# A change to a kernel

A Trainium2 kernel in raw Bass. Each change is traced through the code before it is run; then its result is given, and at the end why.

## The inputs

From the reference program:

~~~python
D_MODEL = 2048
BATCH = 1
SEQ = 512
DEPTH = 1
DEC_BATCH = 8
DEC_SEQ = 4
PAST_LEN = 4096
PAGE_SIZE = 128
D_MIX = D_MODEL
D_A = D_MIX // 2
D_B = D_MIX - D_A
HEAD_A = 64
H_A = D_A // HEAD_A
R_W = D_A // 16
R_A = D_A // 16
R_G = D_A // 8
C_A = 3 * D_A + R_W + R_A + R_G
C_TOT = C_A + 2 * D_B
RWKV_SPLITS = (D_A, 2 * D_A, 3 * D_A, 3 * D_A + R_W, 3 * D_A + R_W + R_A)
N_LRU_BLOCKS = 16
LRU_BW = D_B // N_LRU_BLOCKS
CONV_W = 4
C_LRU = 8.0
P_HEADS = 8
N_KEYS = 128
N_EXPERTS = N_KEYS * N_KEYS
TOPK = 16
D_Q = 256
D_QH = D_Q // 2
PEER_BLOCK = 128
LN_EPS = 1e-5
GN_EPS = 64e-5
ALPHA = (2 * DEPTH) ** 0.25
BETA = (8 * DEPTH) ** -0.25
kernel_name = 'hymba_rwkv7_rglru_peer_decoder_step'
~~~

The reference program's inputs, by name, type and shape:

~~~text
x_prompt: float32 [1, 512, 2048]
x_sample: float32 [8, 4, 2048]
c_prompt: float32 [1, 2048]
c_sample: float32 [8, 2048]
state_shift: float32 [1, 8, 2048]
state_wkv: float32 [1, 8, 16, 64, 64]
state_lru: float32 [1, 8, 1024]
state_conv: float32 [1, 8, 3, 1024]
w_ada: float32 [1, 2048, 12288]
b_ada: float32 [1, 12288]
w_in: float32 [1, 2048, 5376]
mu_shift: float32 [1, 3328]
w0: float32 [1, 1024]
w_w2: float32 [1, 64, 1024]
a0: float32 [1, 1024]
w_a2: float32 [1, 64, 1024]
w_g2: float32 [1, 128, 1024]
k_k: float32 [1, 1024]
k_a: float32 [1, 1024]
r_k: float32 [1, 16, 64]
lnx_w: float32 [1, 1024]
lnx_b: float32 [1, 1024]
conv_w: float32 [1, 4, 1024]
conv_b: float32 [1, 1024]
w_gate_a: float32 [1, 16, 64, 64]
b_gate_a: float32 [1, 1024]
w_gate_i: float32 [1, 16, 64, 64]
b_gate_i: float32 [1, 1024]
lru_lambda: float32 [1, 1024]
w_out: float32 [1, 2048, 2048]
ln1_w: float32 [1, 2048]
ln1_b: float32 [1, 2048]
w_q: float32 [1, 2048, 2048]
sub_keys: float32 [1, 2, 128, 128]
peer_u: float32 [1, 16384, 2048]
peer_v: float32 [1, 16384, 2048]
ln2_w: float32 [1, 2048]
ln2_b: float32 [1, 2048]
~~~

## The kernel

This version passes the check below. Parts that the changes do not touch are left out, as marked.

~~~python
import concourse.bass as bass
from concourse import mybir
from concourse.alu_op_type import AluOpType as ALU
from contextlib import ExitStack
F32 = mybir.dt.float32
F32R = mybir.dt.float32r
U32 = mybir.dt.uint32
I32 = mybir.dt.int32
ACT = mybir.ActivationFunctionType
AX = mybir.AxisListType
P = 128
D = 2048
KT = D // P
SEQ = 512
NB, NS = 8, 4
T = SEQ + NB * NS
# ... lines 17 to 30 left out
NK = 128
HEADS, TOPK = 8, 16
JG = 8
NG = NK // JG
TD = 384
NR4 = NB * NS
# ... lines 37 to 42 left out
ALPHA = 2.0 ** 0.25
# ... lines 44 to 68 left out
def bcast(ap, axis, n):
    v = ap.unsqueeze(axis)
    shape = list(v.shape)
    shape[axis] = n
    return v.broadcast_to(shape)
class Mem:
    used = []
    def __init__(self, nc, stack, tag):
        self.nc, self.stack, self.tag = nc, stack, tag
    def sb(self, name, shape, dt=F32):
        return self.stack.enter_context(self.nc.sbuf_tensor(f"{self.tag}_{name}", shape, dt))
    def sem(self, name):
        s = self.stack.enter_context(self.nc.semaphore(f"{self.tag}_{name}"))
        Mem.used.append(s)
        return s
    def sems(self, name, n):
        return [self.sem(f"{name}{i}") for i in range(n)]
def run(phase, nc, io, g):
    with ExitStack() as stack:
        Mem.used = []
# ... lines 89 to 94 left out
def phase_ada(nc, io, g, stack):
    m = Mem(nc, stack, "ada")
    PS, RING, HT, MOD, PARAM, CS, BADA = (g[x] for x in ("PS", "RING", "HT", "MOD", "PARAM", "CS", "BADA"))
    IDENT, SEL = g["IDENT"], g["SEL"]
    XT = m.sb("XT", [P, KT, T])
# ... lines 100 to 103 left out
    c_in, x_in, b_in, out_sem = m.sem("c_in"), m.sem("x_in"), m.sem("b_in"), m.sem("out")
    w_in = m.sems("w_in", 4)
    (tile_done, sig_ready, cs_ready, bank_free, rows_ready, turned, turned_free, ident_ready, h_ready) = (m.sem(x) for x in (
        "tile_done sig_ready cs_ready bank_free rows_ready turned turned_free ident_ready h_ready").split())
    with nc.Block() as block:
        @block.sync
        def _(sp):
# ... lines 111 to 114 left out
            sp.dma_start(XT[:], io["xT"]).then_inc(x_in, 16)
            sp.dma_start(SHT[:], io["shiftT"]).then_inc(x_in, 16)
            sp.dma_start(PARAM[:], io["par"]).then_inc(x_in, 16)
# ... lines 118 to 125 left out
        def _(act):
# ... lines 127 to 129 left out
            act.sem_inc(bank_free, 2)
            with act.Fori(0, ADA_H // 8) as i:
                for b in range(2):
                    act.wait_ge(tile_done, 8 * i + 4 * b + 4)
                    nc.scalar.activation(MR[:, b, :], PS[:, b, :], ACT.Copy).then_inc(rows_ready, 1)
                    act.drain().then_inc(bank_free, 1)
# ... lines 136 to 148 left out
        def _(pe):
            def group(i, b):
                pe.wait_ge(bank_free, 2 * i + b + 1)
# ... lines 152 to 177 left out
        def _(dve):
# ... lines 179 to 182 left out
            dve.wait_ge(x_in, 48)
            nc.vector.tensor_copy(HT[:, :, SEQ:TP].rearrange("p k (b s) -> p k b s", s=NS + 1)[:, :, :, 0], SHT[:])
            with dve.Fori(0, ADA_H // 8) as i:
                for b in range(2):
                    dve.wait_ge(turned, 2 * i + b + 1)
                    at = bass.ds(8 * i + 4 * b, 4)
                    nc.vector.tensor_tensor(MOD[:, at, :], PS[:, 2 + b, 0:36].rearrange("p (c b) -> p c b", b=9),
                                            bcast(BADA[:, at], 2, 9), ALU.add).then_inc(turned_free, 1)
# ... lines 191 to 197 left out
            xs = XT[:, :, SEQ:T].rearrange("p k (b s) -> p k b s", s=NS)
# ... lines 199 to 203 left out
            nc.vector.tensor_copy(SHO[:, :, 1:9],
                                  HT[:, :, SEQ:TP].rearrange("p k (b s) -> p k b s", s=NS + 1)[:, :, :, NS]).then_inc(h_ready, 1)
def phase_lru(nc, io, g, stack):
    m = Mem(nc, stack, "lru")
    PS, RING, HT, PARAM, LR = g["PS"], g["RING"], g["HT"], g["PARAM"], g["LR"]
    IDENT, BD, MASK, LM, SM, EPSG = (g[x] for x in ("IDENT", "BD", "MASK", "LM", "SM", "EPSG"))
# ... lines 210 to 225 left out
    st_in, out_sem, y_out = m.sem("st_in"), m.sem("out"), g["LRU_OUT"]
    w_in = m.sems("w_in", 4)
    wg_in = m.sems("wg_in", 2)
# ... lines 229 to 231 left out
    (slot_used, wg_used, lr_mm, lr_ev, lr_shift, px_done, pg_done, px_free, pg_free, xp_ready, xc_ready,
     gates_done, gates_free, sig_ready, a_ready, q_ready, s_ready, ge_ready, tile_done, y_ready, iota_ready,
     sp_a, sp_b, sp_c) = (m.sem(x) for x in names)
    y_free, cleared = m.sem("y_free"), m.sem("cleared")
    N0 = 24
    with nc.Block() as block:
        def load_gates(sp, i, slot):
            for blk in range(2):
                rows = slice(64 * blk, 64 * blk + 64)
                sp.dma_start(WG[rows, slot, :, rows], io["w_gate"][i][rows]).then_inc(wg_in[slot], 16)
        @block.sync
        def _(sp):
# ... lines 244 to 249 left out
            sp.wait_ge(cleared, 1)
# ... lines 251 to 314 left out
        def _(act):
            act.wait_ge(cleared, 1)
            for k in range(2):
                act.wait_ge(lr_mm, k + 1)
                nc.scalar.activation(halves(PT[:, k, 1:W1]), PS[:, 2 * k:2 * k + 2, 0:TPH], ACT.Copy).then_inc(lr_ev, 1)
# ... lines 320 to 326 left out
            nc.scalar.activation(SPL[:, 1], SPL[:, 0], ACT.Exp, scale=-1.0).then_inc(sp_b, 1)
            act.wait_ge(sp_a, 2)
            nc.scalar.activation(SPL[:, 3], SPL[:, 2], ACT.Ln).then_inc(sp_b, 1)
            def x_branch(i, par):
# ... lines 331 to 333 left out
                nc.scalar.activation(XP[:, par, 3 + SEQ:].rearrange("p (b s) -> p b s", s=7)[:, :, 3:7],
                                     samples5(PS[:, 1, PB:TPH]), ACT.Copy).then_inc(xp_ready, 1)
# ... lines 336 to 344 left out
            def tile(i, par, last=False):
# ... lines 346 to 352 left out
                nc.scalar.activation(TT[:], RG[:], ACT.Tanh, scale=g["SP8"][:, 0, bass.ds(i, 1)]).then_inc(a_ready, 1)
                nc.scalar.activation(AA[:], RG[:], ACT.Exp, scale=g["SP8"][:, 1, bass.ds(i, 1)]).then_inc(a_ready, 1)
# ... lines 355 to 368 left out
        def _(pool):
# ... lines 370 to 373 left out
            with pool.Fori(0, 8) as i:
                pool.wait_ge(y_ready, i + 1)
                pool.dma_start(io["mix"][8 + i], YB[:]).then_inc(y_out, 16)
                pool.wait_ge(y_out, 16 * i + 16)
                pool.sem_inc(y_free, 1)
        @block.vector
        def _(dve):
# ... lines 381 to 389 left out
            dve.drain().then_inc(cleared, 1)
# ... lines 391 to 449 left out
            def tile(i, par):
# ... lines 451 to 468 left out
                dve.wait_ge(a_ready, 2 * i + 1)
# ... lines 470 to 480 left out
                dve.wait_ge(a_ready, 2 * i + 2)
# ... lines 482 to 502 left out
def phase_rwkv(nc, io, g, stack):
    m = Mem(nc, stack, "rw")
    PS, RING, HT, PARAM, LR = g["PS"], g["RING"], g["HT"], g["PARAM"], g["LR"]
    IDENT, BD, MASK, LM, SM, EPSG = (g[x] for x in ("IDENT", "BD", "MASK", "LM", "SM", "EPSG"))
    MOD, CS, BADA, SEL = g["MOD"], g["CS"], g["BADA"], g["SEL"]
# ... lines 508 to 531 left out
    w_in = m.sems("w_in", 3)
    wlr_in = m.sem("wlr_in")
    si_in, so_out, sp_out, y_out = (g[x] for x in ("SI_IN", "SO_OUT", "SP_OUT", "RW_OUT"))
    MR = m.sb("MR", [P, 3 * P])
    ada_in, ada_used, mr_ready, turned, mod_read = (m.sem(x) for x in "ada_in ada_used mr_ready turned mod_read".split())
    (cleared, slot_used, proj_done, proj_ev, gk_free, banks_idle, act_rows, rows_used, sq_ready, ss_done, ss_ready,
# ... lines 538 to 540 left out
     sd_ready, post_done, mix_free, so_ready, so_free, sp_ready, sp_free) = (m.sem(x) for x in (
# ... lines 542 to 548 left out
    LEVELS = (5, 5, 2)
# ... lines 550 to 561 left out
    with nc.Block() as block:
# ... lines 563 to 614 left out
        def evacuate(act, i):
            A = nc.scalar.activation
            w0, a0 = (PARAM[:, bass.ds(i + PAR[n], 1)] for n in ("w0", "a0"))
            for which in range(6):
# ... lines 619 to 625 left out
                else:
                    A(dst, src, ACT.Copy).then_inc(proj_ev, 1)
            act.drain()
            A(WD[:, 1:W1], WD[:, 1:W1], ACT.Exp, scale=-EXP_HALF).then_inc(rows_in, 1)
# ... lines 630 to 652 left out
        def pe_step(pe, i, step):
# ... lines 654 to 681 left out
            last = LEVELS[step] - 1
# ... lines 683 to 721 left out
            for x in range(2):
                pe.wait_ge(x_ready, 2 * u + (x + 1))
                pe.wait_ge(t_ready, n0 + (2 * last + x + 1))
# ... lines 725 to 807 left out
        def act_step(act, i, step):
# ... lines 809 to 815 left out
            for x in range(2):
                act.wait_ge(x_done, 2 * u + (x + 1))
                A(AXX[:, 2 * x:2 * x + 2, 1, :], PS[:, 4 + x, 0:P].rearrange("p (h c) -> p h c", h=2),
                  ACT.Copy).then_inc(x_ready, 1)
            for lv in range(1, LEVELS[step]):
                for x in range(2):
                    act.wait_ge(z_done, per_level(i, step, 0) + (2 * lv + x + 1))
                    A(ZS[:, 2 * x:2 * x + 2], PS[:, 2 * x, 0:256].rearrange("p (h c) -> p h c", h=2),
                      ACT.Copy).then_inc(z_ready, 1)
            for x in range(2):
                act.wait_ge(aw_done, 2 * u + (x + 1))
                A(AW[:, x].rearrange("p k h c -> p h k c"),
                  PS[:, 4 + x, 0:256].rearrange("p (h k c) -> p h k c", h=2, k=2), ACT.Copy).then_inc(aw_ready, 1)
            act.wait_ge(ada_used, ADA_PAIR * i + (3 * step + MODS[step]))
            A(MR[:, 0:P * MODS[step]], PS[:, 6, 0:P * MODS[step]], ACT.Copy).then_inc(mr_ready, 1)
            if step:
                act.wait_ge(yt_ready, u)
            for x in range(2):
                act.wait_ge(r2_ready, 2 * u + (x + 1))
                A(Y0[:, x], PS[:, 4 + x, 384:512], ACT.Copy).then_inc(y0_ready, 1)
        @block.scalar
        def _(act):
            A = nc.scalar.activation
            act.wait_ge(cleared, 1)
            evacuate(act, 0)
            def pair(i, ahead):
                act.wait_ge(act_rows, i + 1)
                A(SQ[:, 1:W1], KX[:, 1:W1], ACT.Square, scale=PARAM[:, bass.ds(i + PAR["k_k"], 1)]).then_inc(sq_ready, 1)
# ... lines 844 to 853 left out
                A(SQ[:, 0:T], YC[:], ACT.Square).then_inc(ysq_ready, 1)
# ... lines 855 to 861 left out
        def _(pool):
            G = nc.gpsimd
            pool.wait_ge(cleared, 1)
# ... lines 865 to 869 left out
            def pair(i, ahead):
# ... lines 871 to 908 left out
                pool.dma_start(io["mix"][i], YT[:]).then_inc(y_out, 16)
                pool.wait_ge(y_out, 16 * i + 16)
# ... lines 911 to 914 left out
        def prep(dve, i):
# ... lines 916 to 932 left out
            dve.wait_ge(ss_done, i + 1)
# ... lines 934 to 969 left out
        def dve_step(dve, i, step):
# ... lines 971 to 986 left out
            last = LEVELS[step] - 1
# ... lines 988 to 1041 left out
        def dve_modulation(dve, i, step):
# ... lines 1043 to 1045 left out
            nc.vector.tensor_tensor(MOD[:, at, :], PS[:, 6, 3 * P:3 * P + 9 * n].rearrange("p (c b) -> p c b", b=9),
                                    bcast(BADA[:, at], 2, 9), ALU.add).then_inc(mod_read, 1)
# ... lines 1048 to 1080 left out
        def _(dve):
# ... lines 1082 to 1086 left out
            dve.drain().then_inc(cleared, 1)
# ... lines 1088 to 1101 left out
class Norm:
    def __init__(self, nc, m, g, X, wname, bname):
# ... lines 1104 to 1107 left out
        (self.ones_ready, self.mean_done, self.xc_ready, self.sq_ready, self.sq_used, self.sd_ready, self.scaled,
         self.normed) = (m.sem("n_" + x) for x in (
# ... lines 1110 to 1113 left out
    def mean(self, pe, x_ready, kt, first, last):
        pe.wait_ge(x_ready, kt + 1)
        for half in range(2):
            mm = self.nc.tensor.matmul(self.g["PS"][:, 4 + half, 0:TH], self.ONES[:],
                                       self.X[:, bass.ds(kt, 1), TH * half:TH * half + TH].rearrange("p k t -> p (k t)"),
                                       start=first, stop=last)
# ... lines 1120 to 1122 left out
        for kt in range(KT):
            pe.wait_ge(self.sq_ready, kt + 1)
            for half in range(2):
                mm = self.nc.tensor.matmul(self.g["PS"][:, 6 + half, 0:TH], self.ONES[:],
                                           self.SQ[:, kt % 2, TH * half:TH * half + TH],
                                           start=(kt == 0), stop=(kt == KT - 1))
# ... lines 1129 to 1131 left out
        for kt in range(KT):
# ... lines 1133 to 1139 left out
        for kt in range(KT):
# ... lines 1141 to 1143 left out
    def vector(self, dve):
        V, PARAM = self.nc.vector, self.g["PARAM"]
        dve.wait_ge(self.mean_done, 1)
        V.tensor_copy(self.MN[:, 0].rearrange("p (h n) -> p h n", h=2), self.g["PS"][:, 4:6, 0:TH])
        dve.drain()
        for kt in range(KT):
# ... lines 1150 to 1153 left out
        for kt in range(KT):
# ... lines 1155 to 1157 left out
def phase_out(nc, io, g, stack):
    m = Mem(nc, stack, "out")
    PS, MOD, XT, IDENT, XS, XR = g["PS"], g["MOD"], g["XT"], g["IDENT"], g["XS"], g["XR"]
# ... lines 1161 to 1165 left out
    w_in, mix_in = g["W_IN"], m.sems("mix_in", 4)
    (x_in, tile_done, x_ready, bank_free, mh_ready, ml_ready, hi_ready, lo_ready, h2_ready, h2_high, h2_low, xs_done,
     x_out) = (m.sem(x) for x in (
        "x_in tile_done x_ready bank_free mh_ready ml_ready hi_ready lo_ready h2_ready h2_high h2_low xs_done "
        "x_out").split())
    with nc.Block() as block:
        @block.sync
        def _(sp):
# ... lines 1174 to 1182 left out
            sp.dma_start(XT[:], io["xT"]).then_inc(x_in, 16)
            with sp.Fori(0, 7) as i:
                for k in range(2):
                    sp.wait_ge(lo_ready, 2 * i + k + 1)
                    sp.dma_start(WR[:, k, :], io["w_out"][2 * i + (k + 2)]).then_inc(w_in[k], 16)
            for k in range(2):
                sp.wait_ge(lo_ready, KT - 1 + k)
                sp.dma_start(WR[:, k, :], io["w_q"][k]).then_inc(w_in[k], 16)
            for q in range(4):
                sp.wait_ge(norm.normed, 4 * q + 4)
                sp.dma_start(io["x1"][:, 4 * q:4 * q + 4, :], XT[:, 4 * q:4 * q + 4, :]).then_inc(x_out, 16)
            sp.wait_ge(x_out, 64)
        @block.tensor
        def _(pe):
            def tile(i, k, first=False):
                pe.wait_ge(bank_free, 4 * i + k + 1)
                pe.wait_ge(lo_ready, 4 * i + k + 1)
# ... lines 1200 to 1227 left out
        def _(act):
            A = nc.scalar.activation
            def high(k):
                A(r32(WH[:, k % 2]), WR[:, k % 2], ACT.Copy).then_inc(hi_ready, 1)
            act.wait_ge(w_in[0], 16)
            high(0)
            for q in range(4):
                act.wait_ge(mix_in[q], 16)
                A(r32(MH[:, 4 * q:4 * q + 4]), MIX[:, q % 2], ACT.Copy).then_inc(mh_ready, 1)
# ... lines 1237 to 1244 left out
            for kt in range(KT):
                act.wait_ge(h2_ready, kt + 1)
                A(r32(MH[:, kt]), TMP[:, kt % 4], ACT.Copy).then_inc(h2_high, 1)
# ... lines 1248 to 1257 left out
        def _(dve):
            V = nc.vector
            dve.sem_inc(bank_free, 2)
            norm.start(dve)
            def low(i, k):
                dve.wait_ge(hi_ready, 4 * i + k + 1)
                V.tensor_tensor(r32(WL[:, k % 2]), WR[:, k % 2], WH[:, k % 2], ALU.subtract).then_inc(lo_ready, 1)
# ... lines 1265 to 1270 left out
            dve.wait_ge(x_in, 16)
            def group(i, last):
                for k in range(4):
                    ct = 4 * i + k
                    tmp = TMP[:, k % 2]
                    ps = PS[:, 2 * (k % 2):2 * (k % 2) + 2, :]
                    gate = MOD[:, bass.ds(ct + 2 * KT, 1), :].rearrange("p c b -> p (c b)")
# ... lines 1278 to 1282 left out
                    dve.drain().then_inc(bank_free, 1)
                    x = XT[:, bass.ds(ct, 1), :].rearrange("p c t -> p (c t)")
                    V.scalar_tensor_tensor(x, x, ALPHA, tmp, ALU.mult, ALU.add).then_inc(x_ready, 1)
                    if not (last and k >= 2):
# ... lines 1287 to 1292 left out
            for kt in range(KT):
# ... lines 1294 to 1297 left out
                scale, shift = MOD[:, 4 * KT + kt], MOD[:, 3 * KT + kt]
                dve.wait_ge(norm.normed, kt + 1)
                V.tensor_scalar(tmp[:, 0:SEQ], XT[:, kt, 0:SEQ], scale[:, 0:1], shift[:, 0:1], ALU.mult, ALU.add)
                V.tensor_tensor(samples4(tmp[:, SEQ:T]), samples4(XT[:, kt, SEQ:T]), bcast(scale[:, 1:9], 2, NS), ALU.mult)
                dve.drain()
                V.tensor_tensor(samples4(tmp[:, SEQ:T]), samples4(tmp[:, SEQ:T]), bcast(shift[:, 1:9], 2, NS), ALU.add)
                dve.drain().then_inc(h2_ready, 1)
GATE_BATCH = 4
GATES = TD // GATE_BATCH
# ... lines 1307 to 1309 left out
def dots_of(n):
    each = NK - UA
    return range(PICKS * (n - UA) // each, PICKS * (n - UA + 1) // each)
def phase_up(nc, io, g, stack):
    m = Mem(nc, stack, "up")
    PS, IDENT, XS, XR, CF, EI = (g[x] for x in ("PS", "IDENT", "XS", "XR", "CF", "EI"))
    WR, WH, WL, HH, HL = (g[x] for x in ("WR", "WH", "WL", "HH", "HL"))
    ZB = m.sb("ZB", [P, 2, TD])
    RT = m.sb("RT", [P, 3, TD])
    EG = m.sb("EG", [P, NT, 3, P])
    ZS = m.sb("ZS", [P, PICKS])
    IOTA = m.sb("IOTA", [P, NK])
    with ExitStack() as early:
        r = Mem(nc, early, "rt")
        KEYS = r.sb("KEYS", [P, 2, NK])
        QT = r.sb("QT", [P, 2, NT * P])
        SC = r.sb("SC", [P, 4, 2, NT, NK])
# ... lines 1327 to 1338 left out
    OH = m.sb("OH", [P, 2, 2, GATE_BATCH, NK])
    STG = m.sb("STG", [P, 2, NG, 16, JG])
    UR = m.sb("UR", [P, DOT_RING, D])
    w_in, w_base = g["W_IN"], 8 * KT
    (keys_in, used, bank_free, q_ready, sc_done, sc_free, sc_ready, iota_ready, ex_in, ex_ready, eg_ready, rt_ready,
     rt_read, hi_ready, lo_pool, lo_dve, oh_ready, tab_done, tab_free, ur_free,
     dots_done, zs_ready) = (m.sem(x) for x in (
        "keys_in used bank_free q_ready sc_done sc_free sc_ready iota_ready ex_in ex_ready eg_ready rt_ready "
        "rt_read hi_ready lo_pool lo_dve oh_ready tab_done tab_free ur_free "
        "dots_done zs_ready").split())
    z_out, stored, u_in = m.sems("z_out", 2), m.sems("stored", 2), g["U_GOT"]
    NP = NQ + UA
    with nc.Block() as block:
        @block.sync
        def _(sp):
# ... lines 1354 to 1359 left out
            for i in range(2, NQ + NK):
                free(i - 2)
                sp.dma_start(WR[:, i % 2, :], io["w_q"][i] if i < NQ else io["peer_u"][i - NQ]).then_inc(w_in[i % 2], 16)
            for i in range(2):
                free(NQ + NK - 2 + i)
                sp.dma_start(WR[:, i % 2, :], io["peer_v"][i]).then_inc(w_in[i % 2], 16)
        @block.tensor
        def _(pe):
            def query(i):
                pe.wait_ge(bank_free, i + 1)
# ... lines 1370 to 1375 left out
                mm.then_inc(used, 1)
# ... lines 1377 to 1383 left out
            def u_tile(par, lo_sem, lo_value, free_value):
                pe.wait_ge(bank_free, free_value)
                pe.wait_ge(lo_sem, lo_value)
                for kt in range(KT):
                    at = slice(P * kt, P * kt + P)
                    mm = product(nc, PS[:, 2 * par, 0:TD], WH[:, par, at], WL[:, par, at],
                                 HH[:, kt, 0:TD], HL[:, kt, 0:TD], kt == 0, kt == KT - 1)
                mm.then_inc(used, 1)
            def tables(slot, oh, value, free_value):
                pe.wait_ge(tab_free, free_value)
                pe.wait_ge(oh_ready, value)
                for q in range(GATE_BATCH):
                    mm = nc.tensor.matmul(PS[:, 4 + slot, NK * q:NK * q + NK], OH[:, oh, 0, q, :], OH[:, oh, 1, q, :],
# ... lines 1397 to 1409 left out
            for t in range(TD // P):
                for j in range(3):
                    mm = nc.tensor.transpose(PS[:, 4 + t, P * j:P * j + P], EG[:, t, j, :], IDENT[:])
# ... lines 1413 to 1417 left out
            with pe.Fori(0, (NK - UA - GATES) // 8) as it:
# ... lines 1419 to 1421 left out
        def _(act):
            A = nc.scalar.activation
            gd = io["gd"].rearrange("g p t j -> p g t j")
            act.sem_inc(bank_free, 2)
            act.sem_inc(sc_ready, 1)
            def high(i):
                act.wait_ge(w_in[i % 2], w_base + 16 * (i // 2) + 16)
                A(r32(WH[:, i % 2]), WR[:, i % 2], ACT.Copy).then_inc(hi_ready, 1)
            def scores(i):
# ... lines 1431 to 1434 left out
                A(SC[:, head % 4, half, 0:4, :].rearrange("p t k -> p (t k)"), PS[:, 4 + 2 * half, :], ACT.Copy)
                A(SC[:, head % 4, half, 4, :], PS[:, 5 + 2 * half, 0:P], ACT.Copy)
                act.drain().then_inc(sc_ready, 1)
            def gates(b):
# ... lines 1439 to 1442 left out
                A(STG[:, half].rearrange("p g t j -> p t g j")[:, GATE_BATCH * (b % 4):GATE_BATCH * (b % 4) + GATE_BATCH],
                  PS[:, 4 + b % 4, :].rearrange("p (t g j) -> p t g j", t=GATE_BATCH, g=NG), ACT.Copy).then_inc(tab_free, 1)
                if b % 4 == 3:
                    act.wait_ge(tab_free, 4 + b + 1)
                    act.dma_start(gd[:, :, 16 * (b // 4):16 * (b // 4) + 16, :].rearrange("p g t j -> p g (t j)"),
# ... lines 1448 to 1450 left out
            for i in range(NQ):
                act.wait_ge(used, i + 1)
                A(QT[:, i % 2, 0:TH], PS[:, 2 * (i % 2), 0:TH], ACT.Copy)
                A(QT[:, i % 2, TH:SEQ], PS[:, 2 * (i % 2) + 1, 0:SEQ - TH], ACT.Copy)
                A(QT[:, i % 2, SEQ:SEQ + P].rearrange("p (r t) -> p r t", r=REP),
                  bcast(PS[:, 2 * (i % 2) + 1, SEQ - TH:TH], 1, REP), ACT.Copy).then_inc(q_ready, 1)
                act.drain().then_inc(bank_free, 1)
# ... lines 1458 to 1461 left out
            for n in range(NK):
                act.wait_ge(used, NQ + n + 1)
                if n >= 2:
                    act.wait_ge(z_out[n % 2], 16 * (n // 2))
                A(ZB[:, n % 2], PS[:, 2 * (n % 2), 0:TD], ACT.Gelu_apprx_tanh).then_inc(bank_free, 1)
                if n < NK - 2:
                    high(NQ + n + 2)
                act.wait_ge(bank_free, 2 + NQ + n + 1)
# ... lines 1470 to 1473 left out
                if n == UA - 1:
                    for t in range(TD // P):
                        act.wait_ge(rt_ready, t + 1)
                        A(RT[:, :, P * t:P * t + P], PS[:, 4 + t, 0:3 * P].rearrange("p (j t) -> p j t", j=3),
                          ACT.Copy).then_inc(rt_read, 1)
# ... lines 1479 to 1483 left out
            for half in range(2):
                act.wait_ge(stored[half], 16 * (GATES // 8))
                act.wait_ge(z_out[half], 16 * (NK // 2))
        @block.gpsimd
        def _(pool):
            nc.gpsimd.iota(IO16[:], [[1, TOPK]], base=0, channel_multiplier=0,
                           allow_small_or_imprecise_dtypes=True)
            nc.gpsimd.iota(IOTA[:], [[1, NK]], base=0, channel_multiplier=0,
                           allow_small_or_imprecise_dtypes=True).then_inc(iota_ready, 1)
            for i in range(NP):
                pool.wait_ge(hi_ready, i + 1)
# ... lines 1495 to 1504 left out
        def _(dve):
# ... lines 1506 to 1519 left out
            for h in range(HEADS):
# ... lines 1521 to 1525 left out
                V.tensor_tensor(CA[:], bcast(VV[:, 0], 3, TOPK), bcast(VV[:, 1], 2, TOPK), ALU.add)
# ... lines 1527 to 1537 left out
                for j in range(2):
                    V.tensor_tensor(EQ[:, j], bcast(HF[:, j], 3, TOPK), bcast(bcast(IO16[:], 1, TOPK), 1, NT),
                                    ALU.is_equal)
                dve.drain()
                for j in range(2):
                    V.tensor_tensor(EQ[:, j], EQ[:, j], bcast(IF[:, j], 2, TOPK), ALU.mult)
# ... lines 1544 to 1547 left out
            V.scalar_tensor_tensor(EI[:, 0:P], EG[:, 3, 0, :], float(NK), EG[:, 3, 1, :], ALU.mult, ALU.add)
            for r in range(REP):
                rows = slice(NR4 * r, NR4 * r + NR4)
                V.scalar_tensor_tensor(EI[rows, P:PICKS], EG[rows, 4, 0, r:P:REP], float(NK), EG[rows, 4, 1, r:P:REP],
# ... lines 1552 to 1554 left out
            dve.drain()
            V.tensor_tensor(SV[:], SV[:], bcast(SM1[:], 3, TOPK), ALU.subtract)
            dve.drain().then_inc(ex_in, 1)
            dve.wait_ge(ex_ready, 1)
            V.tensor_reduce(SM1[:], SV[:], AX.X, ALU.add)
            dve.drain()
            V.reciprocal(SM1[:], SM1[:])
            dve.drain()
            V.tensor_tensor(EG[:, :, 2, :].rearrange("p t (h k) -> p t h k", h=HEADS), SV[:], bcast(SM1[:], 3, TOPK),
                            ALU.mult)
            dve.drain().then_inc(eg_ready, 1)
            def low(i):
                dve.wait_ge(hi_ready, i + 1)
                V.tensor_tensor(r32(WL[:, i % 2]), WR[:, i % 2], WH[:, i % 2], ALU.subtract).then_inc(lo_dve, 1)
            def one_hot(b):
                if b >= 2:
                    dve.wait_ge(tab_done, b - 1)
                for q in range(GATE_BATCH):
                    t = GATE_BATCH * b + q
                    V.tensor_scalar(OH[:, b % 2, 0, q, :], IOTA[:], RT[:, 0, t:t + 1], RT[:, 2, t:t + 1],
                                    ALU.is_equal, ALU.mult)
                V.tensor_tensor(OH[:, b % 2, 1], bcast(IOTA[:], 1, GATE_BATCH),
                                bcast(RT[:, 1, GATE_BATCH * b:GATE_BATCH * b + GATE_BATCH], 2, NK), ALU.is_equal)
                dve.drain().then_inc(oh_ready, 1)
            def dot(j):
                dve.wait_ge(u_in[j % DOT_RING], 16 * (j // DOT_RING) + 16)
                row = UR[:, j % DOT_RING, :]
                V.scalar_tensor_tensor(row, row, 1.0, (XS if j < P else XR)[:], ALU.mult, ALU.mult,
                                       accum_out=ZS[:, j:j + 1])
                dve.drain().then_inc(ur_free, 1)
            for n in range(UA, NK):
                low(NQ + n)
                if n == UA:
                    dve.wait_ge(rt_read, TD // P)
                for b in batches_of(n):
                    one_hot(b)
                for j in dots_of(n):
                    dot(j)
            dve.drain().then_inc(dots_done, 1)
            dve.wait_ge(zs_ready, 1)
            V.tensor_tensor(CF[:, 0:P], ZS[:, 0:P], EG[:, 3, 2, :], ALU.mult)
            for r in range(REP):
# ... lines 1597 to 1642 stand in the diff
                pe.wait_ge(lo_ready, 16 * gi + (8 * par + c + 1))
                for ct in range(2):
                    pe.wait_ge(bank_free, 32 * gi + (16 * par + 2 * c + ct + 1))
                    for j in range(JG):
                        if c == 0 and ct == 0:
                            pe.wait_ge(bl_ready, 16 * gi + (8 * par + j + 1))
                        at = slice(2 * P * j + P * ct, 2 * P * j + P * ct + P)
                        mm = product(nc, PS[:, (2 * c + ct) % 8, 0:TD], WH[:, c % 2, at], WL[:, c % 2, at],
                                     BH[:, par, j, :], BL[:, par, j, :], j == 0, j == JG - 1)
                    mm.then_inc(ya_ready if ct == 0 else used, 1)
            with pe.Fori(0, NG // 2) as gi:
                for par in range(2):
                    for c in range(8):
                        v_tile(gi, par, c)
        @block.scalar
        def _(act):
            A = nc.scalar.activation
            act.sem_inc(bank_free, 8)
            def high(v):
                act.wait_ge(w_in[v % 2], w_base + 16 * (v // 2) + 16)
                A(r32(WH[:, v % 2]), WR[:, v % 2], ACT.Copy).then_inc(hi_ready, 1)
            def split(a):
                act.wait_ge(a_ready, a + 1)
                A(r32(BH[:, (a // JG) % 2, a % JG, :]), AF[:, a % 2], ACT.Copy).then_inc(bh_ready, 1)
            high(0)
# ... lines 1668 to 1681 stand in the diff
                if j >= ROW_RING:
                    pool.wait_ge(vr_free, j - ROW_RING + 1)
                pool.indirect_dma_start(VR[:, j % ROW_RING, :], None, io["v_rows"],
                                        bass.IndirectOffsetOnAxis(EI[:, j:j + 1], 0)).then_inc(v_in[j % ROW_RING], 16)
            for k in range(ROW_RING):
                pool.wait_ge(v_in[k], 16 * len(range(k, PICKS, ROW_RING)))
        @block.vector
        def _(dve):
            V = nc.vector
            def low(v):
                dve.wait_ge(hi_ready, v + 1)
# ... lines 1693 to 1703 stand in the diff
                dve.wait_ge(bh_ready, a + 1)
                V.tensor_tensor(r32(BL[:, (a // JG) % 2, a % JG, :]), AF[:, a % 2], BH[:, (a // JG) % 2, a % JG, :],
                                ALU.subtract).then_inc(bl_ready, 1)
            def collect(v):
                c = v % 8
                for ct in range(2):
                    if ct == 0:
# ... lines 1711 to 1742 stand in the diff
    MOD, XT, YA, YS, YR, PS, IDENT = (g[x] for x in ("MOD", "XT", "YA", "YS", "YR", "PS", "IDENT"))
# ... lines 1744 to 1777 stand in the diff
            V = nc.vector
            for r in range(REP):
                rows = slice(NR4 * r, NR4 * r + NR4)
# ... lines 1781 to 1797 stand in the diff
        def _(sp):
            for q in range(4):
                sp.dma_start(XT[:, 4 * q:4 * q + 4, :], io["x1"][:, 4 * q:4 * q + 4, :]).then_inc(x_in[q], 16)
            for q in range(4):
                sp.wait_ge(norm.normed, 4 * q + 4)
                sp.dma_start(io["y"][:, 4 * q:4 * q + 4, :], XT[:, 4 * q:4 * q + 4, :]).then_inc(y_out, 16)
            sp.wait_ge(y_out, 64)
def phase_rest(nc, io, g):
    with ExitStack() as tail:
        m = Mem(nc, tail, "tail")
        g.update({
            "WR": m.sb("WR", [P, 2, D]), "WH": m.sb("WH", [P, 2, D]), "WL": m.sb("WL", [P, 2, D]),
            "CF": m.sb("CF", [P, PICKS]), "EI": m.sb("EI", [P, PICKS], U32),
        })
        g["W_IN"] = m.sems("w_in", 2)
        with ExitStack() as first:
            f = Mem(nc, first, "first")
            g.update({"HH": f.sb("HH", [P, KT, T]), "HL": f.sb("HL", [P, KT, T]), "XS": f.sb("XS", [P, D]),
                      "XR": f.sb("XR", [P, D])})
            with ExitStack() as out:
                g["XT"] = Mem(nc, out, "first").sb("XT", [P, KT, T])
# ... lines 1819 to 1825 stand in the diff
def program(nc, io):
    with ExitStack() as top:
        m = Mem(nc, top, "all")
        g = {
            "PS": top.enter_context(nc.psum_tensor("PS", [P, 8, 512], F32)),
            "MOD": m.sb("MOD", [P, ADA, 9]),
            "PARAM": m.sb("PARAM", [P, NPAR]),
            "IDENT": m.sb("IDENT", [P, P]),
            "EPSG": m.sb("EPSG", [P, 2]),
            "U_GOT": m.sems("u_got", DOT_RING), "V_GOT": m.sems("v_got", ROW_RING),
            "LRU_OUT": m.sem("lru_out"), "RW_OUT": m.sem("rw_out"), "SI_IN": m.sem("si_in"),
            "SO_OUT": m.sem("so_out"), "SP_OUT": m.sem("sp_out"),
        }
        with ExitStack() as mixer:
            mx = Mem(nc, mixer, "mix")
            g.update({
                "RING": mx.sb("RING", [P, 4, D]), "HT": mx.sb("HT", [P, KT, TP]),
                "CS": mx.sb("CS", [P, KT, CB]), "SEL": mx.sb("SEL", [P, 9]), "BADA": mx.sb("BADA", [P, ADA]),
                "LR": mx.sb("LR", [P, 2, W1]), "BD": mx.sb("BD", [P, P]), "MASK": mx.sb("MASK", [P, 4, P]),
                "LM": mx.sb("LM", [P, 5, P]), "SM": mx.sb("SM", [P, W1]), "SP8": mx.sb("SP8", [P, 2, 8]),
            })
            run(phase_ada, nc, io, g)
            run(phase_lru, nc, io, g)
            run(phase_rwkv, nc, io, g)
        phase_rest(nc, io, g)
INPUTS = {
    "xT": (P, KT, T), "cT": (P, KT, 9), "shiftT": (P, KT, NB), "w_ada": (ADA, P, D), "b_ada": (P, ADA),
    "par": (P, NPAR), "w_in": (42, P, D), "w_gate": (8, P, 2, 64), "lru0": (P, 8, 8), "conv0": (P, 8, 24),
    "w_lr": (8, P, 2, P), "wkv0": (8, P, NB, 64), "w_out": (KT, P, D), "w_q": (KT, P, D), "keys": (P, 2, NK),
    "peer_u": (NK, P, D), "peer_v": (NK, P, D), "u_rows": (NK * NK, D), "v_rows": (NK * NK, D),
}
OUTPUTS = {
    "y": (P, KT, T), "shift_out": (P, KT, 9), "wkv_p": (8, P, 64), "wkv_s": (8, P, NB, 64), "lru_out": (P, 8, 9),
    "conv_out": (P, 8, 27),
}
SCRATCH = {"mix": (KT, P, T), "x1": (P, KT, T), "gd": (NG, P, TD, JG), "z": (NK, P, TD)}
def laid_out(i):
    import numpy as np
    def cols(v):
        return v.reshape(-1, P).T
    def tiles(w):
        k, c = w.shape
        return w.reshape(k // P, P, c // P, P).transpose(2, 1, 0, 3).reshape(c // P, P, -1)
    def chan(x):
        return x.T.reshape(-1, P, x.shape[0]).transpose(1, 0, 2)
    x = np.concatenate([i["x_prompt"][0], i["x_sample"].reshape(NB * NS, D)])
# ... lines 1872 to 1875 left out
    out = {
# ... lines 1877 to 1886 left out
        "peer_u": i["peer_u"][0].reshape(P, NK, KT, P).transpose(1, 3, 2, 0).reshape(NK, P, D),
        "peer_v": i["peer_v"][0].reshape(P, NG, JG, 8, 2 * P).transpose(1, 3, 0, 2, 4).reshape(NK, P, D),
# ... lines 1889 to 1891 left out
def gathered(o):
# ... lines 1893 to 1898 left out
    return (y[None, :SEQ], y[SEQ:].reshape(NB, NS, D), sh[None, :1], wp[None, None], lru[None, :1], conv[None, :1],
            sh[None, 1:], ws[None], lru[None, 1:], conv[None, 1:])
def kernel(**inputs):
# ... lines 1902 to 1906 left out
    io = {k: nc.dram_tensor(f"in_{k}", s, F32, kind="ExternalInput").ap() for k, s in INPUTS.items()}
    io.update({k: nc.dram_tensor(f"out_{k}", s, F32, kind="ExternalOutput").ap() for k, s in OUTPUTS.items()})
    io.update({k: nc.dram_tensor(f"tmp_{k}", s, F32).ap() for k, s in SCRATCH.items()})
# ... lines 1910 to 1912 left out
~~~

## The check

Each version is built for the chip and then run in the instruction-level simulator with its race detector on. The run must end, and the outputs must be finite and agree with the reference within bounds. A version can fail by a data race, a semaphore race, a deadlock, NaN or inf, wrong values, a read of memory that it has not written, or a refusal by the build. The simulator fills memory that was never written with NaN and refuses most reads of bytes that still belong to an earlier tile.

## Change 1, to the kernel above

~~~diff
--- before.py
+++ after.py
@@ -1597,46 +1597,48 @@
                 rows = slice(NR4 * r, NR4 * r + NR4)
                 V.tensor_tensor(CF[rows, P:PICKS], ZS[rows, P:PICKS], EG[rows, 4, 2, r:P:REP], ALU.mult)
 ROW_RING = 3
+Z_RING = 4
 def phase_down(nc, io, g, stack):
     m = Mem(nc, stack, "dn")
     PS, YA, YS, YR, CF, EI, WR, WH, WL = (g[x] for x in ("PS", "YA", "YS", "YR", "CF", "EI", "WR", "WH", "WL"))
-    GG = m.sb("GG", [P, TD, JG])
-    ZI = m.sb("ZI", [P, 2, TD])
+    GG = m.sb("GG", [P, 2, TD, JG])
+    ZI = m.sb("ZI", [P, Z_RING, TD])
     AF = m.sb("AF", [P, 2, TD])
     BH = m.sb("BH", [P, 2, JG, TD])
     BL = m.sb("BL", [P, 2, JG, TD])
     VR = m.sb("VR", [P, ROW_RING, D])
     w_in, w_base = g["W_IN"], 8 * KT + 8 * (NQ + NK)
-    z_in, v_in = m.sems("z_in", 2), g["V_GOT"]
-    (g_in, gg_free, hi_ready, lo_ready, used, a_ready, bh_ready, bl_ready, ya_ready, bank_free, vr_free,
+    z_in, g_in, v_in = m.sems("z_in", Z_RING), m.sems("g_in", 2), g["V_GOT"]
+    (gg_free, hi_ready, lo_ready, used, a_ready, bh_ready, bl_ready, ya_ready, bank_free, vr_free,
      cleared) = (m.sem(x) for x in (
-        "g_in gg_free hi_ready lo_ready used a_ready bh_ready bl_ready ya_ready bank_free vr_free cleared").split())
+        "gg_free hi_ready lo_ready used a_ready bh_ready bl_ready ya_ready bank_free vr_free cleared").split())
     NV = 8 * NG
     with nc.Block() as block:
         @block.sync
         def _(sp):
             def load_z(a):
-                if a >= 2:
-                    sp.wait_ge(a_ready, a - 1)
-                sp.dma_start(ZI[:, a % 2], io["z"][a]).then_inc(z_in[a % 2], 16)
+                if a >= Z_RING:
+                    sp.wait_ge(a_ready, a - Z_RING + 1)
+                sp.dma_start(ZI[:, a % Z_RING], io["z"][a]).then_inc(z_in[a % Z_RING], 16)
             def load_gates(gi):
-                if gi:
-                    sp.wait_ge(gg_free, gi)
-                sp.dma_start(GG[:], io["gd"][gi]).then_inc(g_in, 16)
+                if gi >= 2:
+                    sp.wait_ge(gg_free, gi - 1)
+                sp.dma_start(GG[:, gi % 2], io["gd"][gi]).then_inc(g_in[gi % 2], 16)
             load_gates(0)
-            for a in range(JG):
+            for a in range(Z_RING):
                 load_z(a)
             load_gates(1)
-            load_z(JG)
+            for a in range(Z_RING, JG + Z_RING):
+                load_z(a)
+            load_gates(2)
             for v in range(NV):
                 if v + 2 < NV:
                     sp.wait_ge(lo_ready, v + 1)
                     sp.dma_start(WR[:, v % 2, :], io["peer_v"][v + 2]).then_inc(w_in[v % 2], 16)
-                a = JG + v + 1
-                if a < NK:
-                    if a % JG == 0:
-                        load_gates(a // JG)
-                    load_z(a)
+                if JG + Z_RING + v < NK:
+                    load_z(JG + Z_RING + v)
+                if v % JG == JG - 1 and v // JG + 3 < NG:
+                    load_gates(v // JG + 3)
         @block.tensor
         def _(pe):
             def v_tile(gi, par, c):
@@ -1668,14 +1670,13 @@
             for a in range(JG):
                 split(a)
             high(1)
+            split(JG)
             for v in range(NV):
-                if JG + v < NK:
-                    if v % JG == 0 and v:
-                        act.wait_ge(used, v)
-                    split(JG + v)
                 if v + 2 < NV:
                     act.wait_ge(used, v + 1)
                     high(v + 2)
+                if JG + v + 1 < NK:
+                    split(JG + v + 1)
         @block.gpsimd
         def _(pool):
             for j in range(PICKS):
@@ -1693,11 +1694,11 @@
                 V.tensor_tensor(r32(WL[:, v % 2]), WR[:, v % 2], WH[:, v % 2], ALU.subtract).then_inc(lo_ready, 1)
             def gated(a):
                 if a % JG == 0:
-                    dve.wait_ge(g_in, 16 * (a // JG) + 16)
-                dve.wait_ge(z_in[a % 2], 16 * (a // 2) + 16)
+                    dve.wait_ge(g_in[a // JG % 2], 16 * (a // JG // 2) + 16)
+                dve.wait_ge(z_in[a % Z_RING], 16 * (a // Z_RING) + 16)
                 if a >= 2:
                     dve.wait_ge(bl_ready, a - 1)
-                V.tensor_tensor(AF[:, a % 2], ZI[:, a % 2], GG[:, :, a % JG], ALU.mult).then_inc(a_ready, 1)
+                V.tensor_tensor(AF[:, a % 2], ZI[:, a % Z_RING], GG[:, a // JG % 2, :, a % JG], ALU.mult).then_inc(a_ready, 1)
                 if a % JG == JG - 1:
                     dve.drain().then_inc(gg_free, 1)
             def rest(a):
@@ -1711,32 +1712,32 @@
                         dve.wait_ge(ya_ready, v + 1)
                     else:
                         dve.wait_ge(used, v + 1)
-                    y = YA[:, 2 * c + ct, 0:TD]
+                    y = YA[:, 2 * c + ct, :]
                     V.tensor_tensor(y, y, PS[:, (2 * c + ct) % 8, 0:TD], ALU.add).then_inc(bank_free, 1)
             def row(j):
                 dve.wait_ge(v_in[j % ROW_RING], 16 * (j // ROW_RING) + 16)
                 y = (YS if j < P else YR)[:]
                 V.scalar_tensor_tensor(y, VR[:, j % ROW_RING, :], CF[:, j:j + 1], y, ALU.mult, ALU.add)
                 dve.drain().then_inc(vr_free, 1)
-            V.memset(YA[:, :, 0:TD], 0.0)
+            V.memset(YA[:], 0.0)
             V.memset(YS[:], 0.0)
             V.memset(YR[:], 0.0)
             low(0)
-            for a in range(JG):
+            for a in range(JG + 1):
                 gated(a)
                 if a:
                     rest(a - 1)
             for v in range(NV):
-                if JG + v - 1 < NK:
-                    rest(JG + v - 1)
                 if v + 1 < NV:
                     low(v + 1)
+                if JG + v < NK:
+                    rest(JG + v)
                 if v:
                     collect(v - 1)
                 for j in range(PICKS * v // NV, PICKS * (v + 1) // NV):
                     row(j)
-                if JG + v < NK:
-                    gated(JG + v)
+                if JG + v + 1 < NK:
+                    gated(JG + v + 1)
             collect(NV - 1)
 def phase_final(nc, io, g, stack):
     m = Mem(nc, stack, "fin")
@@ -1744,34 +1745,34 @@
     SUM4 = m.sb("SUM4", [P, NR4])
     sum4_ready = m.sem("sum4_ready")
     norm = Norm(nc, m, g, XT, "ln2_w", "ln2_b")
-    x_ready, y_out, ys_done, ys_read = (m.sem(x) for x in ("x_ready", "y_out", "ys_done", "ys_read"))
+    SS = m.sb("SS", [P, KT, NR4])
+    x_ready, y_out, ys_done, ss_done, ss_read, x_scaled = (m.sem(x) for x in (
+        "x_ready y_out ys_done ss_done ss_read x_scaled").split())
     x_in = m.sems("x_in", 4)
     with nc.Block() as block:
         @block.tensor
         def _(pe):
-            for kt in range(KT):
-                mm = nc.tensor.transpose(PS[:, kt // 4, P * (kt % 4):P * (kt % 4) + P], YS[:, P * kt:P * kt + P], IDENT[:])
-                if kt % 4 == 3:
-                    mm.then_inc(ys_done, 1)
             pe.wait_ge(sum4_ready, 1)
             for kt in range(KT):
                 mm = nc.tensor.matmul(PS[:, 4, NR4 * kt:NR4 * kt + NR4], YR[:, P * kt:P * kt + P], SUM4[:],
                                       start=True, stop=True)
-            mm.then_inc(ys_done, 1)
+            mm.then_inc(ss_done, 1)
+            for kt in range(KT):
+                nc.tensor.transpose(PS[:, kt // 4, P * (kt % 4):P * (kt % 4) + P], YS[:, P * kt:P * kt + P],
+                                    IDENT[:]).then_inc(ys_done, 1)
             pe.wait_ge(norm.ones_ready, 1)
-            pe.wait_ge(ys_read, 5)
+            pe.wait_ge(ss_read, 1)
             for kt in range(KT):
                 norm.mean(pe, x_ready, kt, first=(kt == 0), last=(kt == KT - 1))
             norm.variance(pe)
         @block.scalar
         def _(act):
+            act.wait_ge(ss_done, 1)
+            nc.scalar.activation(SS[:], PS[:, 4, :].rearrange("p (k t) -> p k t", k=KT), ACT.Copy).then_inc(ss_read, 1)
             for q in range(4):
-                act.wait_ge(ys_done, q + 1)
-                nc.scalar.activation(YA[:, 4 * q:4 * q + 4, TD:SEQ], PS[:, q, :].rearrange("p (k t) -> p k t", k=4),
-                                     ACT.Copy).then_inc(ys_read, 1)
-            act.wait_ge(ys_done, 5)
-            nc.scalar.activation(YA[:, :, SEQ:T], PS[:, 4, :].rearrange("p (k t) -> p k t", k=KT),
-                                 ACT.Copy).then_inc(ys_read, 1)
+                act.wait_ge(x_in[q], 16)
+                nc.scalar.activation(XT[:, 4 * q:4 * q + 4, :], XT[:, 4 * q:4 * q + 4, :], ACT.Copy,
+                                     scale=ALPHA).then_inc(x_scaled, 1)
             norm.scalar(act)
         @block.vector
         def _(dve):
@@ -1781,17 +1782,20 @@
                 V.tensor_copy(SUM4[rows, :], IDENT[rows, rows])
             dve.drain().then_inc(sum4_ready, 1)
             norm.start(dve)
-            dve.wait_ge(ys_read, 5)
+            dve.wait_ge(ss_read, 1)
+            ss = SS[:].rearrange("p k (b s) -> p k b s", s=NS)
+            V.tensor_tensor(ss, ss, bcast(MOD[:, 5 * KT:6 * KT, 1:9], 3, NS), ALU.mult)
+            dve.drain()
             for kt in range(KT):
-                V.tensor_scalar(YA[:, kt, 0:SEQ], YA[:, kt, 0:SEQ], MOD[:, 5 * KT + kt, 0:1], None, ALU.mult)
-            ys = YA[:, :, SEQ:T].rearrange("p k (b s) -> p k b s", s=NS)
-            V.tensor_tensor(ys, ys, bcast(MOD[:, 5 * KT:6 * KT, 1:9], 3, NS), ALU.mult)
-            dve.drain()
-            for kt in range(KT):
+                gate = MOD[:, 5 * KT + kt, 0:1]
                 if kt % 4 == 0:
-                    dve.wait_ge(x_in[kt // 4], 16)
-                V.scalar_tensor_tensor(XT[:, kt, :], XT[:, kt, :], ALPHA, YA[:, kt, :], ALU.mult, ALU.add)\
-                    .then_inc(x_ready, 1)
+                    dve.wait_ge(x_scaled, kt // 4 + 1)
+                    xs = XT[:, kt:kt + 4, SEQ:T]
+                    V.tensor_tensor(xs, xs, SS[:, kt:kt + 4], ALU.add)
+                V.scalar_tensor_tensor(XT[:, kt, 0:TD], YA[:, kt, :], gate, XT[:, kt, 0:TD], ALU.mult, ALU.add)
+                dve.wait_ge(ys_done, 4 * (kt // 4) + 4)
+                V.scalar_tensor_tensor(XT[:, kt, TD:SEQ], PS[:, kt // 4, P * (kt % 4):P * (kt % 4) + P], gate,
+                                       XT[:, kt, TD:SEQ], ALU.mult, ALU.add).then_inc(x_ready, 1)
             dve.drain()
             norm.vector(dve)
         @block.sync
@@ -1819,7 +1823,7 @@
                 run(phase_out, nc, io, g)
             run(phase_up, nc, io, g)
         last = Mem(nc, tail, "last")
-        g.update({"YA": last.sb("YA", [P, KT, T]), "YS": last.sb("YS", [P, D]), "YR": last.sb("YR", [P, D])})
+        g.update({"YA": last.sb("YA", [P, KT, TD]), "YS": last.sb("YS", [P, D]), "YR": last.sb("YR", [P, D])})
         run(phase_down, nc, io, g)
         g["XT"] = last.sb("XT", [P, KT, T])
         run(phase_final, nc, io, g)
~~~

### Trace

1. Inventory of the diff.
   - Buffers: `GG` gains a slot dimension of 2, `ZI` goes from 2 to `Z_RING` = 4 slots, `z_in` becomes 4 semaphores and `g_in` becomes 2.
   - sp: prologue is gates 0, z 0–3, gates 1, z 4–11, gates 2; the loop loads `peer_v`, z `12+v`, and gates at `v % 8 == 7`.
   - act: `split(8)` joins the prologue, `split(9+v)` follows `high(v+2)`, and the `used` wait before `split` goes.
   - dve: `gated` runs one ahead, with new indices; the `rest`, `low` and `collect` order changes; `YA` is `[P, KT, TD]`.
   - Final phase: new `SS`; PE does the `SUM4` products first; act scales `XT` by `ALPHA`; dve reads banks 0–3 directly. `ys_read` is replaced by `ss_read`, `x_scaled` and a finer `ys_done`.

2. Space in `phase_down`, in bytes per partition.
   - Growth is `GG` +12288, `ZI` +3072, `YA` −10240.
   - `WR/WH/WL` 49152, `CF`+`EI` 1280 (PICKS taken as 160), `YA` 24576, `YS`+`YR` 16384, `GG` 24576, `ZI` 6144, `AF` 3072, `BH`+`BL` 49152, `VR` 24576, `MOD` about 3456, `IDENT`+`EPSG` 520. That sums to 202888.
   - The Trainium skill's SBUF page gives about 208 KiB usable. About 10 KB remain for `PARAM`, whose `NPAR` is left out; it would need about 2500 columns to overflow.

3. Do the z loads keep their slots? `load_z(a)` waits `a_ready >= a-3`, so `gated(a-4)`, the last reader of that slot, is complete.
   - For a=4 that is value 1; for a=11, 8; for a=127 (v=115), 124.
   - `gated(a)` waits `z_in[a%4] >= 16*(a//4)+16`: a=8 gives 48, the third load of slot 0. Only one load per semaphore is in flight, since the previous one was consumed.

4. Gates: `load_gates(gi)` waits `gg_free >= gi-1`.
   - gi=2 waits for 1, raised by the drain after `gated(7)`, the last read of slot 0. gi=3 comes at v=7 and waits for 2, after `gated(15)`.
   - v=103 loads gi=15; v=111 gives 17 and is skipped; so 0–15 are each loaded once.
   - `gated(8)` waits `g_in[1] >= 16`, `gated(16)` waits `g_in[0] >= 32`. Precedence makes `a // JG % 2` the group parity. Counts agree.

5. Can `split` overwrite `BH` while PE reads it, now that `if v % JG == 0 and v` is gone?
   - `split(9+v)` stands after `act.wait_ge(used, v + 1)`. At v=7, `split(16)` writes slot 0, last read by tile 7; `used >= 8` means tile 7 has ended, because only the ct=1 product raises `used`.
   - In the middle, v=63 gives `split(72)`, group 9, replacing group 7, whose last tile is 63; `used >= 64`.
   - The last is v=118, `split(127)`, where v+2=120 < 128, so the wait is always taken. v=0..6 and `split(8)` write slot 1 for the first time, each its own column before any reader of that column.
   - `BL`: `rest(16)` waits `bh_ready >= 17`, which follows that same wait. The removed wait is subsumed.

6. `AF` ring: `gated(a)` waits `bl_ready >= a-1`, so `rest(a-2)` has read the slot, and that `rest` itself waited for `split(a-2)`. In the prologue a=8 runs `gated(8)` then `rest(7)`; loop v=0 runs `rest(8)`, then `gated(9)` needing `bl_ready >= 8`. `rest` covers 8–127 for v=0..119, `gated` 9–127 for v=0..118.

7. Is there a cycle of waits?
   - dve at v needs `high(v+1)` (act iteration v−1, or the prologue) for `low(v+1)`, then `split(8+v)` (same iteration) for `rest`, then `used >= v` for `collect(v-1)`. `gated(9+v)` at the end feeds act's `split(9+v)`.
   - act at v needs tile v, which needs `lo_ready` v+1 from dve iteration v−1, `bank_free` up to 2v+2 (8 initial plus collects through tile v−4), and at v=8G `bl_ready >= 8G+8` from `rest(8G+7)` at dve v=8G−1. All are earlier.
   - sp at v needs `lo_ready` v+1 and `a_ready >= 9+v`, met when dve v−1 ends. Weights v+2 are wanted by act at v, and z 12+v by dve at v+3.
   - Start: `load_gates(2)` waits on `gated(7)`, whose data is already queued. Tile 0 has `bl_ready` 8 after the prologue. No cycle appears.

8. `WH`/`WL` reuse is as before: `high(v+2)` follows `used >= v+1`, and `low(v+1)` follows `high(v+1)`. `WR` reload follows `lo_ready`. `collect` adds PSUM into `YA[:, 2c+ct, :]`, TD wide on both sides, one PSUM input; `V.memset(YA[:], 0.0)` writes all of it first.

9. Final phase, PE and act. The 16 products write 32 columns each of bank 4, all with `start=True`. Clearing the bank's bits is harmless, since none accumulates.
   - `ss_done` sits on the last one, and the tensor page says matmuls complete in order. act then reads bank 4 while PE transposes into banks 0–3, so no bank is shared.
   - `norm.mean` writes banks 4 and 5 only after `ss_read >= 1`. The variance uses 6 and 7.

10. Does dve read a bank PE still writes? For kt=0..3 it waits `ys_done >= 4`, all four transposes of bank 0; for kt=12..15, 16. The mean then runs in 4 and 5 while dve reads 0–3. Distinct banks.

11. `XT` ownership: sp loads a quarter, act waits `x_in[q]` and scales in place, dve waits `x_scaled >= kt//4 + 1`.
    - Sample columns 512–543 for four kt are added first, then 0–383, then 384–511, so every column is updated once.
    - `x_ready` is on the third write only. The two writes before it sit in the same Vector queue, which the PSUM page calls strict FIFO, and the datapath is in order, so PE sees all three.
    - `SS` is written by act (`ss_read`), gated by dve, drained, then read. Shapes `[P,16,8,4]` and `[P,4,32]` agree.

12. Operands: `scalar_tensor_tensor` takes one PSUM tensor, one SBUF tensor and the `[P,1]` gate. All start at partition 0, so no quadrant hazard arises. The immediate scale on `ACT.Copy` fits `func(scale * in + bias)`; the Trainium skill mentions special Copy operand handling without detail, a small doubt. The arithmetic stays `ALPHA*x + gate*y`; `YA` columns above TD have no remaining printed reader.

13. Removed waits: `ys_read` 5 protected bank 4 and the copies into `YA`; the copies are gone and `ss_read` guards the bank. `norm.vector` still follows a drain and `mean_done`. Left-out lines of `Norm` cannot be checked but are untouched.

14. Weighing: no fault found. The riskiest new access is `split(9+v)` into a `BH` slot PE used, closed by `act.wait_ge(used, v + 1)`. Residual doubt lies in `NPAR`'s space and Copy's scale. The version is expected to pass.

Verdict before the run: it passes the check (chance of passing: 88 in 100).

### Result

The version passed the check. It also gave the right result on a Trainium2 chip.

## Why change 1 passed

A near version failed with a data race:

~~~text
PsumBankConflict: PSUM bank conflict (core 0): DVE READ(PS) and the earlier PE WRITE(PS) both use PSUM bank 0, partitions 0-31, and nothing orders them: the earlier instruction is PE instruction #21805 and engine DVE is only synchronized with PE instructions through #21802.
Prior Instruction I-19630 :  PE Matmult out=[dt.float32@PS_set+384:[[4096, 128], [1, 128]]] in=[dt.float32@all_IDENT_set:[[128, 128], [1, 128]], dt.float32@last_YS_set+384:[[2048, 128], [1, 128]]] start_tensor_calc=True stop_tensor_calc=True is_transpose=True tile_size=(128, 128) tile_position=(0, 0)  update:S[fin_ys_done]++1
[cut]
~~~

From that version to this one:

~~~diff
--- before.py
+++ after.py
@@ -1794,5 +1794,5 @@
                     V.tensor_tensor(xs, xs, SS[:, kt:kt + 4], ALU.add)
                 V.scalar_tensor_tensor(XT[:, kt, 0:TD], YA[:, kt, :], gate, XT[:, kt, 0:TD], ALU.mult, ALU.add)
-                dve.wait_ge(ys_done, kt + 1)
+                dve.wait_ge(ys_done, 4 * (kt // 4) + 4)
                 V.scalar_tensor_tensor(XT[:, kt, TD:SEQ], PS[:, kt // 4, P * (kt % 4):P * (kt % 4) + P], gate,
                                        XT[:, kt, TD:SEQ], ALU.mult, ALU.add).then_inc(x_ready, 1)
~~~

Each transpose raises `ys_done` by one, and four of them fill one bank: `PS[:, kt // 4, P * (kt % 4):P * (kt % 4) + P]`. In this change dve reads those banks directly, so a count covering only its own 128 columns would leave PE still writing the same bank.

The kept line is `dve.wait_ge(ys_done, 4 * (kt // 4) + 4)`. For kt=0..3 it asks 4, for kt=12..15 it asks 16, so every write to the bank has finished before the first read.

The near version asked `kt + 1`. At kt=0 that is 1. The message fits: the named transpose writes `PS_set+384`, column 384 = 128 × 3, the kt=3 slice of bank 0. DVE was synchronized with PE only through #21802, while the conflicting write is #21805, three later. The bytes differ; the bank is the same.

The deciding rule is on the PSUM page of the Trainium skill and in the message: two engines may not use one bank on the same 32 partitions unordered, whichever columns they touch. That page says a collision gives an error and wrong reads. The near version on a chip is not run; the passing version did run correctly there.

The means write banks 4 and 5 after `pe.wait_ge(ss_read, 1)`, clear of banks 0 to 3.

The trace in hindsight. The forecast was right, and step 10 decided it: it asked whether dve reads a bank PE still writes and recounted the wait as 4 and 16.

Step 4 is false in "v=111 gives 17": 111 // 8 = 13, and 13 + 3 = 16, which `< NG` also rejects, so its conclusion stands.

Step 14 named the `BH` reuse as riskiest, while the near version broke at the bank read. Step 11 rested partly on a guess, that the Vector datapath being in order covers all three writes. Step 2 left `PARAM` unsummed because `NPAR` is not printed. The pass settles that the space fits and that a scaled `ACT.Copy` is accepted; the chip run gave the right result.

To carry over. When a change makes Vector read PSUM directly in place of a staged copy, check that the wait counts every TensorE write into that bank, not only those to the columns read.
